# A change to a kernel

A Trainium2 kernel in Tile. Each change is traced through the code before it is run; then its result is given, and at the end why.

## The inputs

From the reference program:

~~~python
D_MODEL = 2048
BATCH = 1
SEQ = 512
DEPTH = 1
CHUNK = 64
Q_BLOCK = 128
HEAD_DIM = 128
N_HEADS = 4
BRANCH_W = N_HEADS * HEAD_DIM
N_BRANCH = 3
LEFT_CHUNKS = 8
BAND = (LEFT_CHUNKS + 1) * CHUNK
MAX_REL = 128
N_REL = 2 * MAX_REL + 1
QKVG_COLS = N_BRANCH * 4 * BRANCH_W
IN_COLS = QKVG_COLS + N_HEADS + N_BRANCH * D_MODEL
EPS = 1e-6
NEG = -1e30
kernel_name = "hybrid_fox_chunkrel_stickbreak_gated"
_drawn_inputs = setup_inputs
def setup_inputs(seed: int = 0) -> dict:
    key = jax.random.key(seed)
    ks = jax.random.split(key, 10)
    f32 = jnp.float32
    x = jax.random.normal(ks[0], (BATCH, SEQ, D_MODEL), f32)
    norm_g = 1.0 + 0.02 * jax.random.normal(ks[1], (DEPTH, D_MODEL), f32)
    w_in = jax.random.normal(ks[2], (DEPTH, D_MODEL, IN_COLS), f32) * D_MODEL ** -0.5
    b_f = 3.0 + 0.1 * jax.random.normal(ks[3], (DEPTH, N_HEADS), f32)
    b_gate = 0.02 * jax.random.normal(ks[4], (DEPTH, N_BRANCH * D_MODEL), f32)
    qk_norm_g = 1.0 + 0.02 * jax.random.normal(ks[5], (DEPTH, 4, HEAD_DIM), f32)
    rel_bias = 0.5 * jax.random.normal(ks[6], (DEPTH, N_HEADS, N_REL), f32)
    w_up = jax.random.normal(ks[7], (DEPTH, N_BRANCH, BRANCH_W, D_MODEL), f32) * BRANCH_W ** -0.5
    w_out = jax.random.normal(ks[8], (DEPTH, D_MODEL, D_MODEL), f32) * D_MODEL ** -0.5
    return {"x": x, "norm_g": norm_g, "w_in": w_in, "b_f": b_f, "b_gate": b_gate,
            "qk_norm_g": qk_norm_g, "rel_bias": rel_bias, "w_up": w_up, "w_out": w_out}
def setup_inputs(seed=0):
    import zlib
    import numpy as np
    out = dict(_drawn_inputs(seed))
    spreads = {}
    factors = {'norm_g': 7.098, 'b_f': 22.229, 'b_gate': 8.0, 'qk_norm_g': 8.0, 'rel_bias': 3.167}
    for name, (base, spread) in spreads.items():
        noise = np.random.default_rng([zlib.crc32(name.encode()), seed]).standard_normal(out[name].shape)
        drawn = base * np.exp(spread * noise) if base else spread * noise
        out[name] = __import__('jax').numpy.asarray(drawn.astype(out[name].dtype))
    for name, factor in factors.items():
        out[name] = (out[name] * factor).astype(out[name].dtype)
    return out
~~~

## The kernel

This version passes the check below. Parts that the changes do not touch are left out, as marked.

~~~python
import math
from contextlib import ExitStack
import concourse.bass as bass
import concourse.tile as tile
from concourse import mybir
from concourse._compat import with_exitstack
F32 = mybir.dt.float32
F32R = mybir.dt.float32r
BF16 = mybir.dt.bfloat16
AF = mybir.ActivationFunctionType
ALU = mybir.AluOpType
AX = mybir.AxisListType
P = 128
S = 512
D = 2048
HD = 128
NH = 4
W = 512
NB = 3
KT = D // P
QB = S // P
DT = D // P
UK = 8
CH = 4
NQ = 4
HS = S // 2
EPS = 1e-6
NEG = -1e30
WARM = 42
SCALE = HD ** -0.5
LA = 2
A, B, C = 0, 1, 2
Q, K, V, G = 0, 1, 2, 3
PE, ACT, DVE = 0, 1, 2
MARGIN = 0.25
class Event:
    def __init__(self, t=None):
        self.t = t
class Slots:
    def __init__(self, n, kept=0):
        self.free, self.kept = [0.0] * n, kept
class Task:
    def __init__(self, gen, slack, ready):
        self.gen, self.slack, self.ready = gen, slack, ready
        self.prev, self.fin = None, 0.0
        self.engine = self.cost = self.due = self.wait = None
class Flow:
    LATE = (0.3, 0.12, 0.12)
    def __init__(self):
        self.clock = [0.0] * 3
        self.idle = [0.0] * 3
        self.now = self.fin = 0.0
        self.tasks = []
    def set(self, event):
        event.t = self.fin
    def give(self, slots, n=1):
        slots.free += [self.fin] * n
    def spawn(self, gen, slack, ready=None):
        task = Task(gen, slack, self.now if ready is None else ready)
        self.tasks.append(task)
        self.advance(task)
    def advance(self, task):
        while True:
            self.ready = task.ready
            w = task.wait
            if w is None:
                w = next(task.gen, None)
                if w is None:
                    self.tasks.remove(task)
                    task.engine = None
                    return
            task.wait = w
            if isinstance(w, Event):
                if w.t is None:
                    return
                task.ready = max(task.ready, w.t)
            elif callable(w):
                if not w():
                    return
            elif isinstance(w[0], Slots):
                slots, n = w
                if len(slots.free) < n + (slots.kept if task.slack > 1 else 0):
                    return
                slots.free.sort()
                task.ready = max(task.ready, slots.free[n - 1])
                del slots.free[:n]
            else:
                task.engine, task.cost = w[:2]
                if task.engine != task.prev:
                    task.ready = max(task.ready, task.fin)
                    if task.engine == PE:
                        task.ready += MARGIN
                task.due = w[2] if len(w) > 2 else task.ready + task.slack
                return
            task.wait = None
    def run(self):
        while self.tasks:
            best = None
            for t in list(self.tasks):
                if t.engine is None:
                    self.advance(t)
            for t in self.tasks:
                if t.engine is not None:
                    key = (max(self.clock[t.engine], t.ready), t.due)
                    if best is None or key < best[0]:
                        best = key, t
            assert best is not None, [
                (t.gen.__qualname__.split(".")[-1], t.gen.gi_frame.f_lineno,
                 (len(t.wait[0].free), t.wait[1]) if isinstance(t.wait, tuple) else "event") for t in self.tasks]
            (start, _), t = best
            e = t.engine
            self.idle[e] += start - self.clock[e]
            self.now = start
            self.clock[e] = start + t.cost
            t.ready = self.clock[e]
            self.fin = t.fin = self.clock[e] + self.LATE[e]
            t.prev = e
            t.engine = t.wait = None
            self.advance(t)
def mm_us(n, x=1):
    return x * max(0.115, n / 2400 + 0.0133)
def act_us(n, x=1):
    return x * (0.075 + 0.00095 * n)
def dve_us(n, x=1):
    return x * (0.1 + 0.00105 * n)
@with_exitstack
def hybrid_kernel(
    ctx: ExitStack,
    tc: tile.TileContext,
    xT: bass.AP,
    xn: bass.AP,
    consts: bass.AP,
    w_col: bass.AP,
    b_gate: bass.AP,
    rel: bass.AP,
    w_up: bass.AP,
    w_out: bass.AP,
    out: bass.AP,
):
    nc = tc.nc
    PS = bass.MemoryType.PSUM
    cp = ctx.enter_context(tc.tile_pool(name="cp", bufs=1))
    xp = ctx.enter_context(tc.tile_pool(name="xp", bufs=NX))
    wp = ctx.enter_context(tc.tile_pool(name="wp", bufs=3))
    tp = ctx.enter_context(tc.tile_pool(name="tp", bufs=NT))
    sp = ctx.enter_context(tc.tile_pool(name="sp", bufs=8))
    dp = ctx.enter_context(tc.tile_pool(name="dp", bufs=1, space=bass.MemoryType.DRAM))
    pa = ctx.enter_context(tc.tile_pool(name="pa", bufs=4, space=PS))
    pt = ctx.enter_context(tc.tile_pool(name="pt", bufs=4, space=PS))
    uid = [0]
    def nm(s):
        uid[0] += 1
        return f"{s}_{uid[0]}"
    flow = Flow()
    spawn, set_, give = flow.spawn, flow.set, flow.give
    t2s, atts, raws, xps = Slots(NT, KEPT), Slots(4), Slots(NR), Slots(NX)
    accs = Slots(4)
    def t2(s, dt=F32):
        return tp.tile([P, S], dt, tag="t2", name=nm(s))
    def small(s):
        return sp.tile([P, 1], F32, tag="small", name=nm(s))
    def acc():
        return pa.tile([P, S], F32, tag="acc", name=nm("acc"))
    def att():
        return pt.tile([P, S], F32, tag="att", name=nm("att"))
    def f(ap):
        return ap.bitcast(F32)
    def blk(i):
        return slice(i * P, (i + 1) * P)
    LH, RH = slice(0, HS), slice(HS, S)
    def two(ap):
        return ap.rearrange("p (h s) -> p h s", h=2)
    class Parts:
        def __init__(self, s, ev=None):
            self.t = xp.tile([P, 2, 2, HS], F32R, tag="x", name=nm(s))
            self.hi, self.lo = self.t[:, :, 0, :], self.t[:, :, 1, :]
            self.ev = ev or [Event(), Event()]
        def half(self, i):
            return self.t[:, i, 0, :], self.t[:, i, 1, :], self.ev[i]
        def block(self, tb):
            t = self.t[:, tb // 2, :, (tb % 2) * P:(tb % 2 + 1) * P]
            return t[:, 0, :], t[:, 1, :]
    def pair_of(name, dt=F32R):
        return t2(name + "h", dt), t2(name + "l", dt)
    def split(hi, lo, src, n, ev=None, due=(), hi_ev=None):
        yield (ACT, act_us(n), *due)
        nc.scalar.activation(hi, src, AF.Copy)
        if hi_ev is not None:
            set_(hi_ev)
        yield (DVE, dve_us(n), *due)
        nc.vector.tensor_sub(lo, src, f(hi))
        if ev is not None:
            set_(ev)
    def minus(to, a, b):
        nc.vector.scalar_tensor_tensor(to, a, -1.0, b, op0=ALU.mult, op1=ALU.subtract)
    def mm3(ps, lh, ll, rh, rl, start, stop, more=False):
        nc.tensor.matmul(ps, lh, rh, start=start, stop=False, skip_group_check=more)
        nc.tensor.matmul(ps, lh, rl, start=False, stop=False, skip_group_check=more)
        nc.tensor.matmul(ps, ll, rh, start=False, stop=stop, skip_group_check=more)
    def mm(ps, w, x, start=False, stop=False, more=False):
        nc.tensor.matmul(ps, w, x, start=start, stop=stop, skip_group_check=more)
    line = [0.0, 0.0]
    def landing(ready, kb):
        line[0] = max(line[0], ready) + 0.5
        line[1] = max(line[1], line[0] + 1.0) + kb / 370.0
        return line[1] + 1.5
    def fetch(to, src, ready, kb):
        nc.sync.dma_start(to, src)
        return Event(landing(ready, kb))
    def add_up(to, src, ready, kb):
        nc.gpsimd.dma_start(to, src, accum_op=ALU.add)
        line[1] = max(line[1], ready + 1.0) + kb / 170.0
        return Event(line[1] + 2.5)
    def stored(slots, n, kb):
        slots.free += [landing(flow.fin, kb)] * n
    nc.scalar.preload_act_table_set("natural_log_exp_and_others")
    small_in = cp.tile([P, consts.shape[1]], F32, name="small_in")
    nc.scalar.dma_start(small_in, consts)
    gn = small_in[:, 0:KT]
    gqk = small_in[:, KT:KT + 4]
    bfc = small_in[:, KT + 4:KT + 5]
    wf = small_in[:, KT + 5:].rearrange("p (k h) -> p k h", h=NH)
    epsc = cp.tile([P, 1], F32, name="epsc")
    nc.gpsimd.memset(epsc, EPS)
    nhepsc = cp.tile([P, 1], F32, name="nhepsc")
    nc.gpsimd.memset(nhepsc, -0.5 * EPS)
    tmpc = t2("tmpc")
    onef, zerof, nu_f = tmpc[:, blk(0)], tmpc[:, blk(1)], tmpc[:, blk(2)]
    nc.gpsimd.memset(onef, 1.0)
    nc.gpsimd.memset(zerof, 0.0)
    identf = cp.tile([P, P], F32, name="identf")
    nc.gpsimd.affine_select(out=identf, in_=onef, pattern=[[1, P]], base=0, channel_multiplier=-1,
                            compare_op=ALU.is_equal, fill=0.0)
    identb = cp.tile([P, P], BF16, name="identb")
    nc.vector.tensor_copy(identb, identf)
    mska = cp.tile([P, P], BF16, name="mska")
    nc.gpsimd.affine_select(out=nu_f, in_=zerof, pattern=[[-1, P]], base=0, channel_multiplier=1,
                            compare_op=ALU.is_ge, fill=NEG)
    nc.vector.tensor_copy(mska, nu_f)
    mskc = cp.tile([P, P], F32, name="mskc")
    nc.gpsimd.affine_select(out=mskc, in_=zerof, pattern=[[-1, P]], base=0, channel_multiplier=1,
                            compare_op=ALU.is_gt, fill=NEG)
    gq = cp.tile([P, 4], F32, name="gq")
    nc.vector.tensor_copy(gq, gqk)
    for c in (0, 2):
        nc.vector.tensor_scalar_mul(gq[:, c:c + 1], gqk[:, c:c + 1], SCALE)
    junk = cp.tile([P, P], F32, name="junk")
    rstd = cp.tile([P, QB], F32, name="rstd")
    rstd_ev = Event()
    t2s.free = [0.0] * (NT - 1) + [8.0]
    ctx.enter_context(tc.manual_schedule(engines={mybir.EngineType.PE, mybir.EngineType.Activation,
                                                  mybir.EngineType.DVE}))
    units = []
    side = {}
    def at(u, g, slack=5.0):
        side.setdefault(u, []).append((g, slack))
    class Unit:
        def __init__(self, mms, after=None, shape=(2, S), srcs=()):
            self.shape, self.mms, self.after, self.srcs = list(shape), mms, after, srcs
            self.ready_hi, self.ready, self.there, self.raw = Event(), Event(), Event(), None
        def load(self):
            for s in self.srcs:
                yield raws, 1
                self.raw = raw_tile(self.shape)
                self.there.t = fetch(self.raw, s, flow.ready, 256 * self.shape[0]).t
        def split_done(self):
            give(raws)
    def raw_tile(shape=(2, S)):
        return wp.tile([P] + list(shape), F32, tag="raw", name=nm("raw"), bufs=NR)
    def prep(u):
        n = u.shape[0] * S
        u.hi = wp.tile([P] + u.shape, F32R, tag="wh", name=nm("wh"), bufs=LA + 1)
        u.lo = wp.tile([P] + u.shape, F32R, tag="wl", name=nm("wl"), bufs=LA + 1)
        yield u.there
        yield from split(u.hi, u.lo, u.raw, n, u.ready, hi_ev=u.ready_hi)
        u.split_done()
    def products(u, ps, kts, tbs, block, first=False, last=False, bank=None, done=None, outer=False):
        for group in [[tb] for tb in tbs] if outer else [tbs]:
            if bank is not None:
                for tb in group:
                    yield bank[0], 1
                    ps[tb] = bank[1]()
            for j, kt in enumerate(kts):
                for tb in group:
                    yield lambda: block(kt, tb) is not None
                    h, lo, ev = block(kt, tb)
                    yield ev
                    yield PE, mm_us(S, 2)
                    mm(ps[tb], h, u.hi[:, j, :], first and j == 0)
                    mm(ps[tb], lo, u.hi[:, j, :])
            yield u.ready
            for j, kt in enumerate(kts):
                for tb in group:
                    yield PE, mm_us(S)
                    mm(ps[tb], block(kt, tb)[0], u.lo[:, j, :], stop=last and j == len(kts) - 1)
            if last:
                for tb in group:
                    spawn(done(tb), 1.0, flow.fin)
    raw_hi = [Event() for _ in range(KT)]
    raw_ev = [Event() for _ in range(KT)]
    scaled, f_used = [Event() for _ in range(KT)], [Event() for _ in range(KT)]
    used_g = [Event() for _ in range(UK)]
    x1 = [Parts("x1", [raw_ev[k], Event()]) for k in range(UK)]
    x2 = [Parts("x2", [raw_ev[k + UK]] * 2) for k in range(UK)]
    xs = x1 + x2
    t23 = [None] * UK
    t4 = [None] * (UK // 2)
    xraw, x_in = [None] * KT, [Event() for _ in range(KT)]
    first_ps = att()
    atts.free.pop()
    nc.vector.memset(first_ps, 0.0)
    for _ in range(WARM):
        nc.tensor.matmul(first_ps[:, :P], identb, identb, start=True, stop=True)
    xps.free.clear()
    xnat = [xp.tile([P, 2, S], F32, tag="x", name=nm("xn")) for _ in range(UK)]
    give(xps, NX - 3 * UK)
    n_in = [Event() for _ in range(NQ * QB)]
    ssq = cp.tile([P, QB, NQ], F32, name="ssq")
    def prep_x(kt):
        due = (5.0 + 3.2 * kt,)
        yield x_in[kt]
        x = xraw[kt]
        if kt < 2:
            g = gn[:, kt:kt + 1]
            yield (ACT, act_us(S), *due)
            nc.scalar.activation(xs[kt].hi, two(x), AF.Copy, scale=g)
            set_(raw_hi[kt])
            yield (DVE, dve_us(S), *due)
            nc.vector.scalar_tensor_tensor(xs[kt].lo, two(x), g, f(xs[kt].hi), op0=ALU.mult, op1=ALU.subtract)
            set_(raw_ev[kt])
            yield (DVE, 0.5, due[0] + 5.0)
            nc.vector.tensor_scalar_mul(x, x, g)
            set_(scaled[kt])
            return
        if kt < 10:
            yield (DVE, 0.5, *due)
            nc.vector.tensor_scalar_mul(x, x, gn[:, kt:kt + 1])
        else:
            yield (ACT, 0.65, *due)
            nc.scalar.activation(x, x, AF.Copy, scale=gn[:, kt:kt + 1])
        set_(scaled[kt])
        yield from split(xs[kt].hi, xs[kt].lo, two(x), S, raw_ev[kt], due, raw_hi[kt])
    def rsqrt(y, ms, n, tmp, size):
        t, w, v = tmp
        yield ACT, act_us(size)
        nc.scalar.activation(t, ms, AF.Ln, bias=epsc, scale=1.0 / n)
        yield ACT, act_us(size)
        nc.scalar.activation(v, ms, AF.Identity, bias=nhepsc, scale=-0.5 / n)
        yield ACT, act_us(size)
        nc.scalar.activation(t, t, AF.Exp, scale=-0.5)
        yield ACT, act_us(size)
        nc.scalar.activation(w, t, AF.Square)
        yield DVE, dve_us(size)
        nc.vector.tensor_mul(w, w, v)
        yield DVE, dve_us(size)
        nc.vector.scalar_tensor_tensor(y, w, 1.5, t, op0=ALU.add, op1=ALU.mult)
    rd = dp.tile([QB, P], F32, name="rd")
    def norm_x():
        for i in range(NQ * QB):
            yield n_in[i]
            yield ACT, 0.75, 12.0 + 1.5 * i
            x = xnat[i // 2][:, i % 2, :]
            nc.scalar.activation(x, x, AF.Square, accum_out=ssq[:, i // NQ, i % NQ:i % NQ + 1])
        give(xps, UK)
        small_n = cp.tile([P, 4, QB], F32, name="small_n")
        m, tmp = small_n[:, 0, :], [small_n[:, i, :] for i in range(1, 4)]
        yield DVE, 0.2
        nc.vector.tensor_reduce(m, ssq, axis=AX.X, op=ALU.add)
        yield from rsqrt(rstd, m, D, tmp, QB)
        set_(rstd_ev)
        nc.sync.dma_start(rd.rearrange("b p -> p b"), rstd)
    def combos(k):
        due = (70.0 + 3 * k,)
        late = (80.0 + 3 * k,)
        for kt in (k, k + UK):
            yield raw_ev[kt]
            yield f_used[kt]
        a, b = xraw[k], xraw[k + UK]
        q = dve_us(HS)
        yield (DVE, q, *due)
        nc.vector.tensor_sub(a[:, LH], a[:, LH], a[:, RH])
        yield (DVE, q, *due)
        nc.vector.tensor_sub(a[:, RH], b[:, RH], a[:, RH])
        yield (DVE, q, *due)
        minus(b[:, RH], b[:, RH], a[:, LH])
        yield (DVE, q, *due)
        minus(b[:, LH], b[:, RH], b[:, LH])
        yield xps, 1
        t23[k] = Parts("t23")
        h, lo, ev = t23[k].half(0)
        yield from split(h, lo, b[:, RH], HS, ev, late)
        h, lo, ev = t23[k].half(1)
        yield from split(h, lo, a[:, RH], HS, ev, late)
        if k % 2 == 0:
            yield xps, 1
            t4[k // 2] = Parts("t4")
            set_(t4_ev[k // 2])
        yield t4_ev[k // 2]
        h, lo, ev = t4[k // 2].half(k % 2)
        yield from split(h, lo, b[:, LH], HS, ev, late)
        give(t2s)
        yield used_g[k]
        h, lo, ev = x1[k].half(1)
        yield from split(h, lo, a[:, LH], HS, ev, late)
        give(t2s)
    t4_ev = [Event() for _ in range(UK // 2)]
    def strassen_ops(x1, x2, t23, t4):
        def part(ts, i):
            def go(k, tb):
                t = ts[k]
                return t and (*t.block(2 * i + tb), t.ev[i])
            return go
        def quarter(k, tb):
            t = t4[k // 2]
            return t and (*t.block(2 * (k % 2) + tb), t.ev[k % 2])
        return {1: part(x1, 0), 2: part(x2, 0), 3: part(x2, 1), 5: part(x1, 1), 6: part(t23, 0), 7: part(t23, 1),
                4: quarter}
    class Product(Unit):
        def __init__(self, task, p, c):
            super().__init__(task.mms_of(p, c))
            self.task, self.p, self.c = task, p, c
        def load(self):
            task, p, c = self.task, self.p, self.c
            if p in (3, 6):
                return
            yield raws, 1
            self.raw = raw_tile()
            first, more = {1: ((0, 0), None), 2: ((0, 1), None), 4: ((1, 1), None),
                           5: ((1, 1), (1, 0)), 7: ((0, 0), (1, 0))}[p]
            ev = fetch(self.raw, task.src(*first, c), flow.ready, 512)
            if more is not None:
                ev = add_up(self.raw, task.src(*more, c), ev.t, 512)
            self.there.t = ev.t
            if p == 5:
                for q in (6, 3):
                    task.unit(q, c).raw = self.raw
        def split_done(self):
            if self.p in (3, 4, 7):
                give(raws)
            elif self.p in (1, 2):
                spawn(self.sum_up(), 4.0)
        def sum_up(self):
            task, c = self.task, self.c
            own, after = (5, 6) if self.p == 1 else (6, 3)
            to = task.unit(own, c)
            yield to.ready
            yield DVE, dve_us(2 * S)
            nc.vector.tensor_add(to.raw, to.raw, self.raw)
            give(raws)
            set_(task.unit(after, c).there)
    PLAIN = [(p, c) for p in (5, 1, 6, 7, 4, 2, 3) for c in range(CH)]
    class Strassen:
        def __init__(self, src, ops, done, order=PLAIN, other=(), rest=None):
            self.src, self.ops, self.done, self.rest = src, ops, done, rest
            self.order, self.other = order, other
            self.ps, self.ev = {}, {}
            self.v, self.u, self.u2, self.u3 = ([None, None] for _ in range(4))
            self.units = [Product(self, p, c) for p, c in order]
        def unit(self, p, c):
            return self.units[self.order.index((p, c))]
        def event(self, *key):
            return self.ev.setdefault(key, Event())
        def mms_of(self, p, c):
            own = [x for q, x in self.order if q == p]
            first, last = c == own[0], c == own[-1]
            slots, new = (atts, att) if p in self.other else (accs, acc)
            def go(u):
                ps = self.ps.setdefault(p, [None, None])
                if first:
                    yield slots, 2
                    ps[:] = new(), new()
                yield from products(u, ps, (2 * c, 2 * c + 1), (0, 1), self.ops[p], first, last,
                                    done=lambda tb: self.after(p, tb, slots), outer=last)
            return go
        def left(self, name, tb, op):
            if self.rest is None:
                set_(self.event(name, tb))
                return
            yield t2s, 1
            r = t2("xr")
            yield fetch(r, self.rest(name, tb), flow.now, 256)
            yield DVE, dve_us(S)
            op(r)
            give(t2s)
            set_(self.event(name, tb))
        def after(self, p, tb, slots):
            ps = self.ps[p][tb]
            v, u, u2, u3 = self.v, self.u, self.u2, self.u3
            add, sub = nc.vector.tensor_add, nc.vector.tensor_sub
            d = DVE, dve_us(S)
            def finished(name, c):
                spawn(self.done(name, tb, c), 1.0, flow.fin)
            if p in (1, 5):
                yield t2s, 1
                c = t2("v" if p == 5 else "u")
                yield ACT, act_us(S)
                nc.scalar.activation(c, ps, AF.Copy)
                (v if p == 5 else u)[tb] = c
                give(slots)
                set_(self.event(p, tb))
            elif p == 6:
                yield self.event(1, tb)
                yield t2s, 1
                u2[tb] = t2("s")
                yield d
                add(u2[tb], u[tb], ps)
                give(slots)
                set_(self.event(6, tb))
                spawn(self.left("c11", tb, lambda r: add(u[tb], u[tb], r)), 4.0, flow.fin)
            elif p == 7:
                yield self.event(6, tb)
                yield t2s, 1
                u3[tb] = t2("w")
                yield d
                add(u3[tb], u2[tb], ps)
                give(slots)
                yield self.event(5, tb)
                yield d
                add(u2[tb], u2[tb], v[tb])
                spawn(self.left("c12", tb, lambda r: add(u2[tb], u2[tb], r)), 4.0, flow.fin)
                yield d
                minus(v[tb], u3[tb], v[tb])
                spawn(self.left("c21", tb, lambda r: sub(u3[tb], r, u3[tb])), 4.0, flow.fin)
                spawn(self.left("c22", tb, lambda r: add(v[tb], v[tb], r)), 4.0, flow.fin)
                yield self.event("c22", tb)
                finished("c22", v[tb])
            elif p == 4:
                yield self.event("c21", tb)
                yield d
                (minus if self.rest is None else sub)(u3[tb], u3[tb], ps)
                give(slots)
                finished("c21", u3[tb])
            elif p == 2:
                yield self.event("c11", tb)
                yield d
                add(u[tb], u[tb], ps)
                give(slots)
                finished("c11", u[tb])
            else:
                yield self.event("c12", tb)
                yield d
                add(u2[tb], u2[tb], ps)
                give(slots)
                finished("c12", u2[tb])
# ... lines 545 to 547 left out
    fd, fd2 = dp.tile([4, NH, S], F32, name="fd"), dp.tile([NH, S], F32, name="fd2")
    def forget_bias():
        T = S // 32
        lf = cp.tile([P, 5 * T], F32, name="lf")
# ... lines 552 to 585 left out
    def tri(name, dt=F32):
        t = [t2(name, dt) for _ in range(3)]
        return [t[0], t[1][:, :S - P], t[2][:, :S - 2 * P], t[1][:, S - P:]]
    heads = []
    class Head:
        def __init__(self, n, h, last=False):
            self.n, self.h, self.last = n, h, last
            self.prev = heads[-1] if heads else None
            heads.append(self)
            self.hl = [None] * QB
            self.c, self.t, self.ev, self.count = [None] * QB, {}, {}, {}
        def event(self, *key):
            return self.ev.setdefault(key, Event())
        def nth(self, key, n):
            self.count[key] = self.count.get(key, 0) + 1
            return self.count[key] == n
        def got(self, tb, c, src):
            yield rstd_ev
            yield ACT, act_us(S)
            nc.scalar.activation(c, src, AF.Copy, scale=rstd[:, tb:tb + 1])
            self.c[tb] = c
            set_(self.event("c", tb))
        def all_there(self):
            for tb in range(QB):
                yield self.event("c", tb)
        def taken(self):
            if self.nth("taken", 4):
                give(t2s, QB)
        def norms(self):
            yield from self.all_there()
            t = sp.tile([P, 5, 2 * QB], F32, tag="norms", name=nm("norms"), bufs=2)
# ... lines 617 to 623 left out
            for r in (K, Q):
                for tb in range(QB):
                    i = r * QB + tb
                    yield ACT, 0.25
                    c = self.c[tb][:, blk(r)]
                    nc.scalar.activation(c, c, AF.Copy, scale=y[:, i:i + 1])
                set_(self.event("n", r))
        def turned(self, r):
            yield PE, 0.11 * QB
            ps = att()
            for tb in range(QB):
                nc.tensor.transpose(ps[:, blk(tb)], self.c[tb][:, blk(r)], identf)
            self.taken()
            return ps
        def qk(self, r):
# ... lines 639 to 647 left out
            if self.n == C:
                yield from split(h, lo, ps, S)
            else:
                i = 2 * self.n + r
                g = gq[:, i:i + 1]
                yield ACT, act_us(S)
                nc.scalar.activation(h, ps, AF.Copy, scale=g)
                yield DVE, dve_us(S)
                nc.vector.scalar_tensor_tensor(lo, ps, g, f(h), op0=ALU.mult, op1=ALU.subtract)
            give(atts)
            set_(self.event("p", r))
        def values(self):
# ... lines 660 to 663 left out
            for tb in range(QB):
                c = self.c[tb][:, blk(V)]
                yield ACT, act_us(P)
                nc.scalar.activation(h[:, blk(tb)], c, AF.Copy)
                yield DVE, dve_us(P)
                nc.vector.tensor_sub(lo[:, blk(tb)], c, f(h[:, blk(tb)]))
            self.taken()
            set_(self.event("v"))
        def gate(self):
            yield from self.all_there()
            yield t2s, 1
            yield atts, 1
            ps = yield from self.turned(G)
            yield ACT, act_us(S)
            self.t[G] = t2("g")
            nc.scalar.activation(self.t[G], ps, AF.Copy)
            give(atts)
            set_(self.event(G))
        def parts_of(self, j):
            if j < 3:
                yield t2s, 2
                h, lo = pair_of("a")
                self.hl[j] = [t[:, :S - j * P] for t in (h, lo)]
                if j == 1:
                    self.hl[3] = [t[:, S - P:] for t in (h, lo)]
                set_(self.event("hl", j))
            else:
                yield self.event("hl", 1)
        def soft_start(self):
# ... lines 693 to 695 left out
            if n == A:
# ... lines 697 to 699 left out
                yield ev
                yield DVE, dve_us(2 * S)
                nc.vector.tensor_tensor_scan(b, b, b, 0.0, op0=ALU.add, op1=ALU.max)
                set_(self.event("b"))
# ... lines 704 to 711 left out
        def soft_scores(self, i):
# ... lines 713 to 725 left out
            done = self.nth("s", QB)
            yield DVE, dve_us(m) + 0.15
            b = self.bias[:, :m] if n == A else self.bias[:, S - m:]
            nc.vector.tensor_tensor_reduce(out=p, in0=ps, in1=b, scale=1.0, scalar=-3e38, op0=ALU.add, op1=ALU.max,
                                           accum_out=mx)
            nc.vector.tensor_scalar_mul(mx, mx, -1.0)
            give(atts)
            yield ACT, act_us(m) + 0.25
            nc.scalar.activation(p, p, AF.Exp, bias=mx, accum_out=sm)
            if done:
                give(t2s, 5)
            yield DVE, 0.16
            nc.vector.reciprocal(sm, sm)
            yield ACT, act_us(m) + 0.1
            nc.scalar.activation(p, p, AF.Copy, scale=sm)
            set_(self.event("s", i))
        def soft_trans(self, j):
# ... lines 743 to 752 left out
            if self.nth("t", QB):
                give(t2s, 3)
            yield from split(*self.hl[j], ps[:, j * P:], S - j * P, self.event("a", j))
            give(atts)
        def turn(self):
            if self.prev is not None:
                yield self.prev.event("o", QB - 1)
        def stick_start(self):
            yield from self.turn()
            yield t2s, 3
            self.p = tri("p")[::-1]
            set_(self.event("room"))
        def stick_scores(self, i):
# ... lines 766 to 775 left out
            z = self.p[i]
            yield ACT, act_us(m)
            nc.scalar.activation(z, ps, AF.Copy, scale=SCALE)
            give(atts)
            yield DVE, dve_us(P)
            nc.vector.tensor_add(z[:, blk(i)], z[:, blk(i)], mskc)
            yield t2s, 1
            t = t2("lk")[:, :m]
            yield DVE, dve_us(m)
            nc.vector.scalar_tensor_tensor(t, z, -1.0, z, op0=ALU.mult, op1=ALU.min)
            yield ACT, act_us(m)
            nc.scalar.activation(t, t, AF.Exp)
            yield ACT, act_us(m)
            nc.scalar.activation(t, t, AF.Ln, bias=1.0)
            yield DVE, dve_us(m)
            nc.vector.scalar_tensor_tensor(t, z, 0.0, t, op0=ALU.max, op1=ALU.add)
            yield DVE, dve_us(2 * m)
            back = t[:, ::-1]
            nc.vector.tensor_tensor_scan(back, back, back, 0.0, op0=ALU.add, op1=ALU.max)
            yield DVE, dve_us(m)
            nc.vector.tensor_sub(z, z, t)
            give(t2s)
            yield ACT, act_us(m)
            nc.scalar.activation(z, z, AF.Exp)
            set_(self.event("s", i))
        def silu(self):
# ... lines 802 to 804 left out
            y = self.y = t2("y")
            a, v = (ACT, act_us(S)), (DVE, dve_us(S))
            yield a
            nc.scalar.activation(y, g, AF.Abs)
# ... lines 809 to 820 left out
        def av(self, j):
# ... lines 822 to 839 left out
            yield self.event("g")
            yield DVE, dve_us(S)
            nc.vector.tensor_mul(self.y, self.y, self.o)
            give(atts)
            set_(self.event("y"))
            if not self.last:
                yd[self.n, self.h] = dp.tile([P, S], F32, name=nm("yd"))
# ... lines 847 to 863 left out
    def group(n, h):
        return n * NH + h
    def gate_group(i):
        return NB * NH + i
    def brow(i):
        yield t2s, 1
        b = brows[i] = t2("bg")
        brow_ev[i].t = fetch(b, b_gate[i:i + 1, :].to_broadcast([P, S]), flow.now, 256).t
    brows, brow_ev, brow_used = {}, {i: Event() for i in range(NB * NQ)}, {}
    def spill(i, tb, c, src):
        yield brow_ev[i]
        yield rstd_ev
        yield DVE, dve_us(S)
        nc.vector.scalar_tensor_tensor(c, src, rstd[:, tb:tb + 1], brows[i], op0=ALU.mult, op1=ALU.add)
        brow_used[i] = brow_used.get(i, 0) + 1
        if brow_used[i] == QB:
            give(t2s)
        key = (i // NQ, i % NQ, tb)
        gl[key] = dp.tile([P, S], F32, name=nm("gl"))
        nc.sync.dma_start(gl[key], c)
        stored(t2s, 1, 256)
    def quad(parts, g, done, early=False):
        ps = [None] * QB
        tbs = range(QB)
        def block(kt, tb):
            h, lo = xs[kt].block(tb)
            return h, lo, raw_ev[kt]
        def mms(kts):
            def go(u):
                first, last = kts[0] == 0, kts[-1] == KT - 1
                if not early or last:
                    bank = (accs, acc) if first else None
                    yield from products(u, ps, kts, tbs, block, first, last, bank, done=lambda tb: done(tb, ps[tb]),
                                        outer=first or last)
                    if not early:
                        for kt in kts:
                            if kt < UK:
                                set_(used_g[kt])
                else:
                    if first:
                        yield accs, QB
                        ps[:] = [acc() for _ in tbs]
                    for part in range(3):
                        if part == 2:
                            yield u.ready
                        for j, kt in enumerate(kts):
                            yield (raw_hi[kt], raw_ev[kt], raw_ev[kt])[part]
                            yield PE, mm_us(S, QB)
                            w = u.lo if part == 2 else u.hi
                            for tb in tbs:
                                mm(ps[tb], block(kt, tb)[part == 1], w[:, j, :], kt + part == 0)
                if early and (kts[-1] + 1) % 4 == 0:
                    four = range(kts[-1] - 3, kts[-1] + 1)
                    for kt in four:
                        yield scaled[kt]
                    yield PE, 0.97
                    for j, kt in enumerate(four):
                        nc.tensor.matmul(first_ps[32 * j:32 * j + NH, :], wf[:, kt, :], xraw[kt],
                                         start=kt < 4, stop=kt >= KT - 4, tile_position=(0, 32 * j))
                    for kt in four:
                        set_(f_used[kt])
            return go
        def src(kts):
            w = w_col[g, kts[0] // 2]
            return w if len(kts) == 2 else w[:, kts[0] % 2:kts[0] % 2 + 1, :]
        return [Unit(mms(k), shape=(len(k), S), srcs=[src(k)]) for k in parts]
    def take_f():
        yield t2s, 1
        yield ACT, act_us(S)
        v = t2("f")
        nc.scalar.activation(v, first_ps, AF.Copy)
        give(atts)
        for j in range(4):
            nc.sync.dma_start(fd[j], v[32 * j:32 * j + NH, :])
        stored(t2s, 1, 16)
        f_ev.t = flow.fin + 3.0
    def first_head():
        hd = Head(C, 0)
        def done(tb, ps):
            yield t2s, 1
            yield from hd.got(tb, t2("c"), ps)
            give(accs)
        units.extend(quad([[0], [1]] + [[k, k + 1] for k in range(2, KT, 2)], group(C, 0), done, True))
        units[-1].after = take_f
        u0 = len(units)
        at(u0 - 2, lambda: brow(0))
        def gates_done(tb, ps):
            yield t2s, 1
            c = t2("c")
            yield from spill(0, tb, c, ps)
            give(accs)
        units.extend(quad([[k, k + 1] for k in range(0, KT, 2)], gate_group(0), gates_done))
        at(u0 + OFF["fb"], forget_bias)
# ... lines 957 to 962 left out
        def done(name, tb, c):
            if name in ("c11", "c12"):
                return spill(i, tb + 2 * (name == "c12"), c, c)
            return hd.got(tb + 2 * (name == "c22"), c, c)
        def src(m, half, c):
            return w_col[groups[m], CH * half + c]
# ... lines 969 to 979 left out
    def freed(slots, n, event=None):
        def go():
            slots.free += [flow.fin] * n
            if event is not None:
                set_(event)
            return
            yield
        return go
    for u, n in ((end - 20, UK), (end - 12, UK), (end - 8, UK // 2), (end, UK)):
        at(u, freed(xps, n))
    def split_y(i):
        def go():
# ... lines 992 to 997 left out
            else:
                yield t2s, 1
                t = t2("yr")
                yield fetch(t, yd[n, h], flow.now, 256)
            yield from split(ys[i].hi, ys[i].lo, two(t), S, y_ev[i])
            give(t2s)
        return go
    for i in range(NB * NH - 1):
        at(end - 17 + i, split_y(i))
    at(end + 1, split_y(NB * NH - 1))
    sig, sig_ev = {}, {}
    def gates_of(n, g, tb):
        yield last_head.event("hl", 2)
        yield t2s, 1
        t = sig[n, g, tb] = t2("sg")
        yield fetch(t, gl[n, g, tb], flow.now, 256)
        yield last_head.event("g")
        yield ACT, act_us(S) + 0.1
        nc.scalar.activation(t, t, AF.Sigmoid)
        set_(sig_ev[n, g, tb])
    merged, merged_ev = {}, {}
    def up_units(g, b):
        n = (C, B, A)[b]
        ps = [None] * QB
        for tb in range(QB):
            sig_ev[n, g, tb] = Event()
            merged_ev[b, g, tb] = Event()
        def taken(tb):
            yield sig_ev[n, g, tb]
            t = sig[n, g, tb]
            yield DVE, dve_us(S)
            nc.vector.tensor_mul(t, ps[tb], t)
            give(accs)
            if b == 0:
                merged[g, tb] = t
            else:
                yield merged_ev[b - 1, g, tb]
                yield DVE, dve_us(S)
                nc.vector.tensor_add(merged[g, tb], merged[g, tb], t)
                give(t2s)
            set_(merged_ev[b, g, tb])
        def mms(i):
            def block(k, tb):
                y = b * NH + 2 * i + k
                return ys[y] and (*ys[y].block(tb), y_ev[y])
            def go(u):
                yield from products(u, ps, (0, 1), range(QB), block, i == 0, i == 1, None if i else (accs, acc),
                                    done=taken, outer=True)
            return go
        return [Unit(mms(i), srcs=[w_up[g, b, i]]) for i in range(2)]
    m1, m2, m23, m4 = [None] * UK, [None] * UK, [None] * UK, [None] * (UK // 2)
    m4_ev = [Event() for _ in range(UK // 2)]
    kept_m, m1_ev, mus = {}, [Event() for _ in range(UK)], {}
    def turned_m(g, i):
        for tb in range(QB):
            yield merged_ev[NB - 1, g, tb]
        yield atts, 1
        yield PE, 0.11 * QB
        ps = att()
        for tb in range(QB):
            nc.tensor.transpose(ps[:, blk(tb)], merged[g, tb][:, blk(i)], identf)
        turns[g] = turns.get(g, 0) + 1
        if turns[g] == QB:
            give(t2s, QB)
        yield t2s, 1
        yield ACT, act_us(S)
        m = t2("m")
        nc.scalar.activation(m, ps, AF.Copy)
        give(atts)
        k = 4 * g + i
        if k < UK:
            kept_m[k] = m
            spawn(merged_a(k, m), 4.0, flow.fin)
        else:
            spawn(merged_b(k - UK, m), 3.0, flow.fin)
    turns = {}
    def merged_a(k, a):
        yield DVE, dve_us(HS)
        nc.vector.tensor_sub(a[:, RH], a[:, LH], a[:, RH])
        yield xps, 1
        m1[k] = Parts("m1", [m1_ev[k]] * 2)
        yield from split(m1[k].hi, m1[k].lo, two(a), S, m1_ev[k])
    def merged_b(k, b):
        a = kept_m[k]
        yield m1_ev[k]
        yield t2s, 1
        t = t2("mt")
        if k % 2 == 0:
            yield t2s, 1
            mus[k // 2] = t2("mu")
        u = mus[k // 2][:, RH if k % 2 else LH]
        q = DVE, dve_us(HS)
        yield q
        minus(t[:, LH], b[:, RH], a[:, RH])
        yield q
        minus(t[:, RH], t[:, LH], a[:, LH])
        give(t2s)
        yield q
        minus(u, t[:, LH], b[:, LH])
        yield xps, 1
        ev = Event()
        m23[k] = Parts("m23", [ev, ev])
        yield from split(m23[k].hi, m23[k].lo, two(t), S, ev)
        give(t2s)
        if k % 2 == 0:
            yield xps, 1
            m4[k // 2] = Parts("m4")
            set_(m4_ev[k // 2])
        yield xps, 1
        ev = Event()
        m2[k] = Parts("m2", [ev, ev])
        yield from split(m2[k].hi, m2[k].lo, two(b), S, ev)
        give(t2s)
        yield m4_ev[k // 2]
        h, lo, ev = m4[k // 2].half(k % 2)
        yield from split(h, lo, u, HS, ev)
        if k % 2:
            give(t2s)
    for g in (0, 2, 1, 3):
        for b in range(NB):
            for tb in range(QB):
                at(len(units) - 3 + tb // 2, lambda n=(C, B, A)[b], g=g, tb=tb: gates_of(n, g, tb))
            units.extend(up_units(g, b))
        for i in range(QB):
            at(len(units) - 1, lambda g=g, i=i: turned_m(g, i))
    for b in range(NB):
        at(len(units) - 2 * (NB - 1 - b), freed(xps, NH))
    mops = strassen_ops(m1, m2, m23, m4)
    def out_task(i):
        where = dict(c11=(0, 0), c12=(2, 0), c21=(0, 1), c22=(2, 1))
        def place(name, tb):
            b, q = where[name]
            return b + tb, 2 * i + q
        def done(name, tb, c):
            yield ACT, 0.05
            nc.scalar.dma_start(out[place(name, tb)[0], place(name, tb)[1]], c)
            stored(t2s, 1, 256)
        def rest(name, tb):
            return xn[place(name, tb)[0], place(name, tb)[1]]
        def src(m, half, c):
            return w_out[2 * i + m, CH * half + c]
        order, other = PLAIN, ()
        if i == 0:
            order = [(p, c) for cs in ((0, 1), (2, 3)) for p in (5, 1, 6) for c in cs]
            order += PLAIN[3 * CH:]
            other = (6,)
        return Strassen(src, mops, done, order, other, rest).units
    for i in range(2):
        units.extend(out_task(i))
    def loads():
        def x(kt):
            yield t2s, 1
            xraw[kt] = t2("x")
            x_in[kt].t = fetch(xraw[kt], xT[kt], 0.0, 256).t
        def n(i):
            n_in[i].t = fetch(xnat[i // 2][:, i % 2, :], xn[i // NQ, i % NQ], 0.0, 256).t
        order = [("x", 0), ("w", 0), ("x", 1), ("w", 1), ("x", 2), ("x", 3), ("w", 2)] + [("n", i) for i in range(4)]
        order += [("x", 4), ("x", 5), ("w", 3)] + [("n", i) for i in range(4, 8)]
        order += [("x", 6), ("x", 7), ("w", 4)] + [("n", i) for i in range(8, 12)]
        order += [("x", 8), ("x", 9), ("w", 5)] + [("n", i) for i in range(12, 16)]
        for i in range(6, 9):
            order += [("x", 2 * i - 2), ("x", 2 * i - 1), ("w", i)]
        for kind, i in order:
            if kind == "x":
                yield from x(i)
            elif kind == "n":
                n(i)
            else:
                yield from units[i].load()
        for u in units[9:]:
            yield from u.load()
    def stream():
        for i, u in enumerate(units):
            for g, slack in side.pop(i, ()):
                spawn(g(), slack, flow.fin)
            for j in range(LA + 1) if i == 0 else (i + LA,):
                if j < len(units):
                    spawn(prep(units[j]), 2.5, flow.fin)
            yield u.ready_hi
            yield from u.mms(u)
            if u.after is not None:
                spawn(u.after(), 0.0, flow.fin)
    line[0] = 0.8
    flow.fin = 5.0
    spawn(loads(), 0.0, 0.0)
    for kt in range(KT):
        spawn(prep_x(kt), 5.0)
    spawn(norm_x(), 5.0)
    for k in range(UK):
        spawn(combos(k), 5.0)
    spawn(stream(), 1e9)
    flow.run()
    assert not side, side
NT = 20
KEPT = 1
NX = 28
NR = 7
OFF = dict(cs=4, ct=12, co=14, s=8, t=14, o=16, s1=3, t1=4, o1=5, fb=8)
_OUT = (QB, NQ, P, S)
def kernel(**inputs):
    import numpy as np
    import concourse.bacc as bacc
    from concourse.bass_utils import run_bass_kernel_spmd
    g = {k: np.ascontiguousarray(v) for k, v in inputs.items()}
    w = g["w_in"][0]
    nq = NB * 4 * W
    def chunks(a, rows):
        return a.reshape(rows // (2 * P), 2, P, -1, S).transpose(3, 0, 2, 1, 4)
    heads = w[:, :nq].reshape(D, NB, 4, NH, HD).transpose(0, 1, 3, 2, 4).reshape(D, nq)
    w_col = chunks(np.concatenate([heads, w[:, nq + NH:]], axis=1), D)
    bf = np.repeat(g["b_f"][0], P // NH).reshape(P, 1)
    consts = [g["norm_g"][0].reshape(KT, P).T, g["qk_norm_g"][0].T, bf,
              w[:, nq:nq + NH].reshape(KT, P, NH).transpose(1, 0, 2).reshape(P, KT * NH)]
    rel = g["rel_bias"][0]
    at = np.clip(np.arange(P)[:, None] + S - P - np.arange(S)[None, :], -128, 128) + 128
    arrays = {
        "xT": g["x"][0].T.reshape(DT, P, S),
        "xn": g["x"][0].reshape(QB, P, DT // NQ, S).transpose(0, 2, 1, 3),
        "consts": np.concatenate(consts, axis=1),
        "w_col": w_col,
        "b_gate": g["b_gate"][0].reshape(NB * NQ, S),
        "rel": rel[:, at],
        "w_up": np.stack([chunks(u, W) for u in g["w_up"][0][::-1]], axis=1),
        "w_out": chunks(g["w_out"][0], D),
    }
    arrays = {k: np.ascontiguousarray(v) for k, v in arrays.items()}
    nc = bacc.Bacc("TRN2", target_bir_lowering=False, num_devices=1)
    args = [nc.dram_tensor(f"in_{k}", v.shape, mybir.dt.from_np(v.dtype), kind="ExternalInput").ap()
            for k, v in arrays.items()]
    args.append(nc.dram_tensor("out_0", _OUT, F32, kind="ExternalOutput").ap())
    with tile.TileContext(nc, schedule_with_timeline_sim=True) as tc:
        hybrid_kernel(tc, *args)
    r = run_bass_kernel_spmd(nc, [{f"in_{k}": v for k, v in arrays.items()}], core_ids=[0])
    o = np.asarray(r.results[0]["out_0"])
    return np.ascontiguousarray(o.transpose(0, 2, 1, 3).reshape(1, S, D))
~~~

## The check

Each version is built for the chip and then run in the instruction-level simulator with its race detector on. The run must end, and the outputs must be finite and agree with the reference within bounds. A version can fail by a data race, a semaphore race, a deadlock, NaN or inf, wrong values, a read of memory that it has not written, or a refusal by the build. The simulator fills memory that was never written with NaN and refuses most reads of bytes that still belong to an earlier tile. Tile gives a tile its slot at its first write; tiles of one tag take their slots in the order in which the code first writes them, while other ready work may be reordered; a deadlock over slots is found when the kernel is built. The race detector takes semaphore waits and drains, with what follows from them, as order. Queue order serves between TensorE's matmuls and transposes, except in the row-tile case below; on another engine it does not order a compute instruction's write after an earlier compute instruction's read, whatever the distance. It also counts as data races, when nothing orders them, two engines on one PSUM bank and 32-partition quadrant, reads included; two matmuls from different row tiles of one tiling mode into one bank and quadrant; and two Pool instructions in which different Q7 cores both read or both write the same 16 partitions, the cores being counted from each operand's start partition. A wait on an engine's compute instruction covers its earlier compute instructions. Most reads of SBUF or PSUM bytes last written under another tensor's name are refused, padding included.

## Change 1, to the kernel above

~~~diff
--- before.py
+++ after.py
@@ -270,7 +270,7 @@
     def prep(u):
         n = u.shape[0] * S
         u.hi = wp.tile([P] + u.shape, F32R, tag="wh", name=nm("wh"), bufs=LA + 1)
-        u.lo = wp.tile([P] + u.shape, F32R, tag="wl", name=nm("wl"), bufs=LA + 1)
+        u.lo = wp.tile([P] + u.shape, F32R, tag="wl", name=nm("wl"), bufs=LA)
         yield u.there
         yield from split(u.hi, u.lo, u.raw, n, u.ready, hi_ev=u.ready_hi)
         u.split_done()
@@ -1191,7 +1191,7 @@
 NT = 20
 KEPT = 1
 NX = 28
-NR = 7
+NR = 8
 OFF = dict(cs=4, ct=12, co=14, s=8, t=14, o=16, s1=3, t1=4, o1=5, fb=8)
 _OUT = (QB, NQ, P, S)
 def kernel(**inputs):
~~~

### Trace

1. The diff. Hunk 1: tag `wl` in pool `wp` goes from `bufs=LA + 1` (3) to `bufs=LA` (2). `wh` stays at 3. Hunk 2: `NR` goes from 7 to 8, which sizes both `raws = Slots(NR)` and tag `raw` (`bufs=NR`).

2. Space. A `[P, 2, S]` tile of 4-byte elements takes 2*512*4 = 4096 bytes per partition. `wl` gives back 4096 and `raw` takes 4096, so the total of `wp` does not move and hunk 1 pays for hunk 2.

3. Does the eighth raw slot break an order? `load` yields `raws, 1` before `raw_tile`, and `split_done` or `sum_up` gives the slot back after the last reader is emitted. Model and pool both hold 8. One more tile may be fetched ahead, and Tile makes its DMA wait for the old tile's readers. Hunk 2 closes there.

4. Could two `wl` slots let a write land on live data? The tile of unit i+2 takes the slot of unit i at its first write, `nc.vector.tensor_sub(lo, src, f(hi))`. Tile generates the wait for the matmuls that read `u.lo` of unit i. No overwrite or race follows; what it costs is a new wait of DVE on PE.

5. Is that wait known to the flow model? `prep` yields `u.there`, an ACT step and a DVE step. Nothing in it acquires a `wl` slot, so the emitted orders come out as though the slot were free. `manual_schedule` covers PE, Activation and DVE, so those engines keep the emitted orders.

6. Trips of `stream`. At i = 0 it spawns `prep` for units 0, 1 and 2. At i = 1 it spawns unit 3, at i = 50 unit 52, and in the last two trips none. Thus `prep(units[i + 2])` is spawned before the matmuls of unit i. With three slots, unit i+2 took the slot of unit i-1, whose matmuls were all emitted earlier on PE. With two slots it takes that of unit i, whose `u.lo` matmuls are the last ones in the unit still to be emitted.

7. Start of the kernel: does the new wait close a cycle at once? The DVE write of lo[2] waits for part 2 of unit 0, which needs `raw_hi[0]`, `raw_ev[0]` and lo[0]. Load order is x0, w0, x1, w1, x2, x3, w2, so the DVE work for x0 and lo[0] should be emitted before lo[2]. No certain cycle here, only a stall.

8. A middle trip. A two-row unit over two banks has 4 (kt, tb) pairs at three matmuls of 0.227 us, 2.7 us; a four-bank unit takes 5.4 us. `prep` needs act_us(1024) = 1.05 and dve_us(1024) = 1.18, so its DVE step can start about 1.2 us into the unit, ahead of the lo matmuls of unit i. In a `quad` unit with `outer=False`, those lo matmuls fill only the last 1.8 us.

9. Does PE need later DVE work before it reaches them? The heads run beside `stream` with smaller slack, and `stream` has 1e9, so head steps on PE are placed in between unit i's matmuls whenever ready. In `qk`, after the transposes, DVE writes `lo` (0.64 us) and sets `("p", r)`. In `soft_trans`, DVE writes the lo part of `self.hl[j]` and sets `("a", j)`. The PE consumers are in `soft_scores`, `stick_scores` and `av`, whose waiting lines are partly left out; these parts are three-product operands, which PE reads.

10. The cycle: DVE order is lo[i+2], then a head's lo part. PE order is the head matmul reading that part, then the remaining `u.lo` matmuls of unit i. DVE stands at lo[i+2] for the slot, PE stands at the head matmul for DVE. In-order queues cannot pass it. It needs one DVE step of about 0.6 us plus `MARGIN` 0.25 to fit between lo[i+2] and the end of unit i.

11. Is one such placement likely? There are twelve heads with several score, transpose and value steps each. The long units leave about 3 us after lo[i+2] is emitted. `accs` adds another path: if PE waits on a bank in unit i for a DVE evacuation emitted behind lo[i+2], as with `taken` waiting on `sig_ev`, the same cycle closes. A schedule without any instance would be a coincidence.

12. Weighing. Space balances, raw slots are matched, and data are protected by generated waits, so wrong values or stale reads are not expected. The unmodelled `wl` slot wait against pinned engine orders is the fault, and the forecast is a deadlock found when the kernel is built. The left-out head lines keep the exact first instance unnamed.

Verdict before the run: it deadlocks (chance of passing: 9 in 100).

### Result

The version deadlocked.

~~~text
DeadlockException: Deadlock detected!
Tile raw_1754_9127 (needed by I-9128, InstDMACopy from kernel.py::208) is waiting for a slot of tag 'raw' of pool 'wp' (bufs=8); all of that tag's slots are held by raw_1701_8876, raw_1707_8903, raw_1708_8915, raw_1720_8974, raw_1724_8992, raw_1725_9001, raw_1735_9035, raw_1746_9088.
Tile wl_1750_9104 (needed by I-9126, InstTensorTensor from kernel.py::191) is waiting for a slot of tag 'wl' of pool 'wp' (bufs=2); all of that tag's slots are held by wl_1723_8990, wl_1727_9013.
If the tiles on a line above must be live at the same time, raise bufs= for their tag or give some of them another tag.
  line 1228, in kernel: with tile.TileContext(nc, schedule_with_timeline_sim=True) as tc:
~~~

## Trying a fix

Steps 5, 6 and 10 found it: `wl_1750_9104`, written by I-9126 (`tensor_sub` in `split`), needs a slot held by `wl_1723_8990` or `wl_1727_9013`. The message's `raw` line (`bufs=8`) likely follows from the blocked DVE. `split` must await unit j-2's last matmul.

~~~diff
--- before.py
+++ after.py
@@ -183,9 +183,11 @@
     def pair_of(name, dt=F32R):
         return t2(name + "h", dt), t2(name + "l", dt)
-    def split(hi, lo, src, n, ev=None, due=(), hi_ev=None):
+    def split(hi, lo, src, n, ev=None, due=(), hi_ev=None, room=None):
         yield (ACT, act_us(n), *due)
         nc.scalar.activation(hi, src, AF.Copy)
         if hi_ev is not None:
             set_(hi_ev)
+        if room is not None:
+            yield room
         yield (DVE, dve_us(n), *due)
         nc.vector.tensor_sub(lo, src, f(hi))
@@ -259,4 +261,5 @@
             self.shape, self.mms, self.after, self.srcs = list(shape), mms, after, srcs
             self.ready_hi, self.ready, self.there, self.raw = Event(), Event(), Event(), None
+            self.used = Event()
         def load(self):
             for s in self.srcs:
@@ -268,10 +271,10 @@
     def raw_tile(shape=(2, S)):
         return wp.tile([P] + list(shape), F32, tag="raw", name=nm("raw"), bufs=NR)
-    def prep(u):
+    def prep(u, room):
         n = u.shape[0] * S
         u.hi = wp.tile([P] + u.shape, F32R, tag="wh", name=nm("wh"), bufs=LA + 1)
         u.lo = wp.tile([P] + u.shape, F32R, tag="wl", name=nm("wl"), bufs=LA)
         yield u.there
-        yield from split(u.hi, u.lo, u.raw, n, u.ready, hi_ev=u.ready_hi)
+        yield from split(u.hi, u.lo, u.raw, n, u.ready, hi_ev=u.ready_hi, room=room)
         u.split_done()
     def products(u, ps, kts, tbs, block, first=False, last=False, bank=None, done=None, outer=False):
@@ -1173,7 +1176,8 @@
             for j in range(LA + 1) if i == 0 else (i + LA,):
                 if j < len(units):
-                    spawn(prep(units[j]), 2.5, flow.fin)
+                    spawn(prep(units[j], units[j - LA].used if j >= LA else None), 2.5, flow.fin)
             yield u.ready_hi
             yield from u.mms(u)
+            set_(u.used)
             if u.after is not None:
                 spawn(u.after(), 0.0, flow.fin)
~~~

The low part of unit j is emitted only after every matmul of unit j-2, so at most two `wl` tiles are unfinished and the emitted orders agree with the slot waits. An event per unit, unlike a plain slot count, lets no later unit take an earlier one's place. Space stays balanced. Raw slots are returned later and the emitted order shifts, which could exhaust `t2s` in the flow model; that is the main risk. Chance of passing: 77 in 100.

The patched version passed the check.

The pass confirms that emitting `u.lo` of unit j after unit j-2 cures the fault with `bufs=LA` and `NR = 8` both kept; the patched version was not run on a chip. "`split` must await unit j-2's last matmul" is too strong as a rule for the emitted order: the write may also be emitted earlier, where nothing that PE must pass before the last `u.lo` matmul of unit j-2 waits for work emitted behind that write. Given up is preparing that low part during unit j-2. The feared exhaustion of `t2s` did not occur.

## Why change 1 failed

The rule comes from the code: under `manual_schedule` the orders of PE, Activation and DVE are those that the flow model emits, so a slot wait is safe where it points to work already emitted. Before the change, three `wl` slots met that rule: unit i+2 reused the slot of unit i-1, whose matmuls had been emitted before `prep(units[i + 2])` was spawned.

On a chip. The build stops while the instructions are being ordered, so no program exists and nothing reaches a chip.

The trace in hindsight. The forecast was right. Steps 5 and 6 decided it: no `wl` slot in the flow model, and unit i+2 reusing the slot of unit i before its matmuls are emitted.

Step 10 is false in "It needs one DVE step of about 0.6 us plus `MARGIN` 0.25": a shorter step such as dve_us(P) = 0.23 in `values` would serve, and `LATE` adds 0.12, so a full 512-column step needs 0.64 + 0.12 + 0.25 = 1.01. Step 6 is false where it calls the `u.lo` matmuls the last ones in the unit: in the `early` units that end at `kt` 3, 7, 11 and 15, the matmuls into `first_ps` follow them. The slot waits only for the `u.lo` ones, so the finding does not change.

The result shows that some placement closed a cycle. Steps 9 and 11 rested on left-out head lines and on likelihood, and which head or bank wait closed it stays open. Step 3's raw count stands, since the patched version passes with `NR = 8`; that the held raw slots followed from the stopped subtraction is likely but was not tested alone.

To carry over. When a tag loses a slot in a kernel whose engine orders are fixed by hand, find which earlier tile the next first write displaces and check that the displaced tile's last use is emitted before that write, or that the order model makes the write wait for it. Where the write is emitted first, it is still safe if nothing that must come before that last use waits for work emitted behind the write.
